# A change to a kernel

A Trainium2 kernel in Tile. Each change is traced through the code before it is run; then its result is given, and at the end why.

## The inputs

From the reference program:

~~~python
D_MODEL = 1024
BATCH = 1
SEQ = 256
DEPTH = 1
DEC_BATCH = 1
DEC_SEQ = 2048
PAST_LEN = 512
GRID_W = 64
EXPAND = 2
D_MIX = EXPAND * D_MODEL
D_SSD = D_MIX // 2
D_CONF = D_MIX - D_SSD
SSD_HEAD_DIM = 64
SSD_HEADS = D_SSD // SSD_HEAD_DIM
SSD_GROUPS = 2
HEADS_PER_GROUP = SSD_HEADS // SSD_GROUPS
D_STATE = 128
SSD_CONV_W = 5
SSD_CONV_CH = D_SSD + 2 * SSD_GROUPS * D_STATE
CHUNK = 128
N_DIR = 2
CONF_CONV_W = 31
EPS = 1e-6
I_Z = D_SSD
I_XBC = I_Z + SSD_CONV_CH
I_DT = I_XBC + N_DIR * SSD_HEADS
I_GA = I_DT + D_CONF
I_GB = I_GA + D_CONF
IN_COLS = I_GB + D_CONF
kernel_name = "hybrid_ssd_conformer_diffusion_step"
_drawn_inputs = setup_inputs
def setup_inputs(seed: int = 0) -> dict:
    key = jax.random.key(seed)
    ks = jax.random.split(key, 24)
    f32 = jnp.float32
    nrm = lambda k, shape, s: jax.random.normal(k, shape, f32) * s
    dt0 = jnp.exp(jax.random.uniform(ks[12], (DEPTH, N_DIR, SSD_HEADS), f32,
                                     np.log(1e-3).astype(np.float32), np.log(1e-1).astype(np.float32)))
    return {
        "x_prompt": nrm(ks[0], (BATCH, SEQ, D_MODEL), 1.0),
        "x_sample": nrm(ks[1], (DEC_BATCH, DEC_SEQ, D_MODEL), 1.0),
        "state_ssd": nrm(ks[2], (DEC_BATCH, DEPTH, N_DIR, SSD_HEADS, SSD_HEAD_DIM, D_STATE), 0.1),
        "c": nrm(ks[3], (DEC_BATCH, D_MODEL), 1.0),
        "c_ctx": nrm(ks[4], (D_MODEL,), 1.0),
        "w_mod": nrm(ks[5], (DEPTH, D_MODEL, 3 * D_MODEL), 0.2 * D_MODEL ** -0.5),
        "b_mod": nrm(ks[6], (DEPTH, 3 * D_MODEL), 0.02),
        "g_pre": 1.0 + nrm(ks[7], (DEPTH, D_MODEL), 0.1),
        "g_post": 1.0 + nrm(ks[8], (DEPTH, D_MODEL), 0.1),
        "w_in": nrm(ks[9], (DEPTH, D_MODEL, IN_COLS), D_MODEL ** -0.5),
        "ssd_conv_w": nrm(ks[10], (DEPTH, SSD_CONV_W, SSD_CONV_CH), SSD_CONV_W ** -0.5),
        "ssd_conv_b": nrm(ks[11], (DEPTH, SSD_CONV_CH), 0.01),
        "ssd_a_log": jnp.log(jax.random.uniform(ks[13], (DEPTH, N_DIR, SSD_HEADS), f32, 1.0, 16.0)),
        "ssd_dt_bias": dt0 + jnp.log(-jnp.expm1(-dt0)),
        "ssd_d": 1.0 + nrm(ks[14], (DEPTH, SSD_HEADS), 0.1),
        "ssd_norm_g": 1.0 + nrm(ks[15], (DEPTH, D_SSD), 0.1),
        "conf_conv_w": nrm(ks[16], (DEPTH, CONF_CONV_W, D_CONF), CONF_CONV_W ** -0.5),
        "conf_conv_b": nrm(ks[17], (DEPTH, D_CONF), 0.01),
        "conf_ln_g": 1.0 + nrm(ks[18], (DEPTH, D_CONF), 0.1),
        "conf_ln_b": nrm(ks[19], (DEPTH, D_CONF), 0.01),
        "w_out": nrm(ks[20], (DEPTH, D_MIX, D_MODEL), D_MIX ** -0.5),
    }
def setup_inputs(seed=0):
    import zlib
    import numpy as np
    out = dict(_drawn_inputs(seed))
    spreads = {}
    factors = {'state_ssd': 8.0,
     'g_post': 5.111,
     'ssd_conv_b': 3.146,
     'ssd_d': 7.882,
     'ssd_norm_g': 5.106,
     'conf_conv_b': 8.0,
     'conf_ln_g': 8.0,
     'conf_ln_b': 64.0}
    for name, (base, spread) in spreads.items():
        noise = np.random.default_rng([zlib.crc32(name.encode()), seed]).standard_normal(out[name].shape)
        drawn = base * np.exp(spread * noise) if base else spread * noise
        out[name] = __import__('jax').numpy.asarray(drawn.astype(out[name].dtype))
    for name, factor in factors.items():
        out[name] = (out[name] * factor).astype(out[name].dtype)
    return out
~~~

## The kernel

This version passes the check below. Parts that the changes do not touch are left out, as marked.

~~~python
from contextlib import ExitStack
import concourse.bass as bass
import concourse.tile as tile
from concourse import mybir
from concourse.masks import make_identity
from concourse._compat import with_exitstack
F32 = mybir.dt.float32
F32R = mybir.dt.float32r
BF16 = mybir.dt.bfloat16
AF = mybir.ActivationFunctionType
ALU = mybir.AluOpType
MUL, ADD, SUB, MAX, MIN = ALU.mult, ALU.add, ALU.subtract, ALU.max, ALU.min
PSUM = bass.MemoryType.PSUM
DRAM = bass.MemoryType.DRAM
P = 128
D = 1024
KT = D // P
NH = 16
HD = 64
NT = 18
NCTX = 2
LAT = 2048
EPS = 1e-6
HTILES = 9
BLK = 3
BN = BLK * P
NK1 = 6
Z0, XBC0, DT0, GA0, GB0, GS0 = 0, 1024, 2560, 2592, 3616, 4640
NCT = 12
# ... lines 30 to 35 left out
NEG = -1.0e30
LN_FLOOR = 2.0611536181902037e-09
def merge(a, na, b, nb):
    steps, x, y = [], 0, 0
    for _ in range(na + nb):
        if y * na >= x * nb and x < na or y >= nb:
            steps.append(a)
            x += 1
        else:
            steps.append(b)
            y += 1
# ... lines 47 to 53 stand in the diff
    nc = tc.nc
    V, S, G, T, DMA = nc.vector, nc.scalar, nc.gpsimd, nc.tensor, nc.sync
    const = ctx.enter_context(tc.tile_pool(name="const", bufs=1))
    psp = ctx.enter_context(tc.tile_pool(name="psum", bufs=1, space=PSUM))
    drp = ctx.enter_context(tc.tile_pool(name="dram", bufs=1, space=DRAM))
    def bank(tag, name):
        return psp.tile([P, 512], F32, tag=tag, name=name, bufs=4)
    def dram(name, shape):
        return drp.tile(shape, F32, tag=name, name=name)
    XB = [dram(f"xb{h}", [NCT * P, n]) for h, n in ((0, N1), (1, N2))]
    HALO = dram("halo", [NCT, P, 130])
    ZS = [dram(f"zs{h}", [D, HTILES * P]) for h in range(2)]
    GL = [dram(f"gl{j}", [P, NT * P]) for j in range(KT)]
    GS = [dram(f"gs{h}", [D, HTILES * P]) for h in range(2)]
    CVC = dram("cvc", [NCTX * P, D])
    CVL = dram("cvl", [LAT, D])
    YP = [dram(f"yp{i}", [P, D]) for i in range(NT)]
    ST = [dram(f"st{i}", [P, D]) for i in range(NT)]
# ... lines 72 to 74 left out
    def xb_slice(i, c0, n):
        h = 0 if i < 8 else 1
        off = i * P if i < 2 else (258 + (i - 2) * P if i < 8 else (i - 8) * P)
# ... lines 78 to 81 left out
    ident = const.tile([P, P], F32, name="ident")
# ... lines 83 to 87 left out
    ones = const.tile([P, P], F32, name="ones")
# ... lines 89 to 91 left out
    SH = const.tile([P, 2, KT], F32, name="SH")
    lnq = const.tile([P, 4, KT], F32, name="lnq")
# ... lines 94 to 97 left out
    b3 = lambda t: t.rearrange("p (h c) -> p h c", c=HD)
    bh = lambda t: t.unsqueeze(2).to_broadcast([P, 8, HD])
    def rstd_of(pool, ms, name):
        r = pool.tile([P, 1], F32, tag="rstd", name=name, bufs=4)
        G.tensor_tensor(r, ms, nhalf, ALU.pow)
        return r
# ... lines 104 to 109 left out
    def state_out(d, Ssrc, pool, tag, bufs):
        for g in range(2):
            ps = bank("ss", f"so{d}{g}")
            for c in range(4):
                T.transpose(ps[:, c * P:(c + 1) * P], Ssrc[g][:, c * P:(c + 1) * P], ident)
            so = pool.tile([P, 512], F32, tag=tag, name=f"son{d}{g}", bufs=bufs)
# ... lines 116 to 123 stand in the diff
            for c in range(4):
                T.transpose(ps[:, c * P:(c + 1) * P], st[:, 4 * g + c, :], ident)
            S.copy(Sdst[g], ps)
    ph_h = ExitStack()
    hp = ph_h.enter_context(tc.tile_pool(name="hp", bufs=1, side="right"))
    wp = ph_h.enter_context(tc.tile_pool(name="wp", bufs=1, side="right"))
    evp = ph_h.enter_context(tc.tile_pool(name="evp", bufs=1, side="right"))
    ph_a = ExitStack()
    pa = ph_a.enter_context(tc.tile_pool(name="pa", bufs=1))
    ph_c = ExitStack()
    cp = ph_c.enter_context(tc.tile_pool(name="cp", bufs=1, side="right"))
    def ev(name):
        return evp.tile([P, BN], F32, tag="ev", name=name, bufs=4)
    def big(name):
        return cp.tile([P, D], F32, tag="x4", name=name, bufs=2)
    def slab(name):
        return cp.tile([P, 1284], F32, tag="c5", name=name, bufs=4)
    rw = pa.tile([P, 64], F32, name="rw")
    DMA.dma_start(rw, rows[0:64].partition_broadcast(P))
    dcol = pa.tile([P, 8], F32, name="dcol")
# ... lines 144 to 146 left out
    nega = pa.tile([P, 32], F32, name="nega")
# ... lines 148 to 151 left out
    G.affine_select(triu, ones, pattern=[[1, P]], compare_op=ALU.is_ge, fill=0.0, base=0, channel_multiplier=-1)
    G.affine_select(tril, ones, pattern=[[-1, P]], compare_op=ALU.is_ge, fill=0.0, base=0, channel_multiplier=1)
# ... lines 154 to 157 left out
    wdt = pa.tile([P, KT, 32], F32, name="wdt")
    DMA.dma_start(wdt, w_in[:, DT0:DT0 + 32].rearrange("(k p) n -> p k n", p=P))
    DT = pa.tile([P, HTILES, 32], F32, name="DT")
    WB = pa.tile([P, NT, 32], F32, name="WB")
    WS = pa.tile([P, NT, 32], F32, name="WS")
    eTf = pa.tile([P, NT, NH], F32, name="eTf")
    Sf = [pa.tile([P, 512], F32, name=f"Sf{g}") for g in range(2)]
    sc = pa.tile([P, 2, 8], F32, name="sc")
    csl = cv[:, C_C:C_C + 16].rearrange("p (a k) -> p a k", k=8)
    S.activation(sc, csl, AF.Tanh, scale=0.5)
    V.tensor_scalar(sc, sc, 0.5, 0.5, MUL, ADD)
    V.tensor_tensor(sc, sc, csl, MUL)
    mps = [bank("mm", f"mps{n}") for n in range(4)]
    for k in range(KT):
        wm = [hp.tile([P, D], F32, tag=f"h{k % 3}{'ab'[n]}", name=f"wm{k}_{n}") for n in range(2)]
        for n in range(2):
            DMA.dma_start(wm[n], w_mod[k * P:(k + 1) * P, n * D:(n + 1) * D])
        for n in range(4):
            T.matmul(mps[n][0:2, :], sc[:, :, k], wm[n // 2][:, (n % 2) * 512:(n % 2 + 1) * 512],
                     start=(k == 0), stop=(k == KT - 1))
    mcol = bank("ss", "mcol")
    for q in range(16):
        m = ev(f"mr{q}")[0:2, :P]
        (V.tensor_copy if q % 2 else S.copy)(m, mps[q // 4][0:2, (q % 4) * P:(q % 4 + 1) * P])
        T.transpose(mcol[:, 2 * q:2 * q + 2], m, ident[0:2, 0:2])
    mc = mcol[:, 0:32].rearrange("p (s k a) -> p s a k", s=2, k=8)
    V.tensor_tensor(SH, mc[:, 0], cv[:, C_BSH:C_BSH + 8].unsqueeze(1).to_broadcast([P, 2, 8]), ADD)
# ... lines 185 to 194 stand in the diff
            DMA.dma_start(xt, xa[i * P:(i + 1) * P, :])
            junk = cp.tile([P, D], BF16, tag="junk", name=f"xj{i}", bufs=1)
# ... lines 197 to 225 stand in the diff
        for u in range(2):
            ks = slice(4 * u, 4 * u + 4)
            wr = wp.tile([P, 4, P], F32, tag="wr", name=f"wr{c0}_{len(wcols)}{u}", bufs=3)
            DMA.dma_start(wr, w_in[u * 512:(u + 1) * 512, c0:c0 + P].rearrange("(k p) n -> p k n", p=P))
            S.copy(wh[:, ks, :], wr)
            G.tensor_tensor(wl[:, ks, :], wr, wh[:, ks, :].bitcast(F32), SUB)
        return wh, wl
    wcols = []
    for half in range(2):
        wcols += [XBC0 + ct * P for ct in range(NCT)]
        for j in range(8):
            wcols += [GB0 + j * P, GA0 + j * P]
        wcols += [Z0 + j * P for j in range(8)] + [GS0 + j * P for j in range(8)]
    wq = []
    def next_w():
        while len(wq) < 3 and wcols:
            wq.append(load_w(wcols.pop(0)))
        return wq.pop(0)
    def mm_cm(ps, w, h):
        wh, wl = w
        hh, hl = h
        for k in range(KT):
# ... lines 248 to 253 stand in the diff
        ta, tb, tcx = slab(f"dta{half}"), slab(f"dtb{half}"), slab(f"dtc{half}")
        v = DT
        f3 = lambda t, o: t[:, o:o + n * 32].rearrange("p (i h) -> p i h", h=32)
        e, s, q, dt = f3(ta, 0), f3(ta, 288), f3(ta, 576), f3(ta, 864)
        s2, la, lc, tot = f3(tb, 0), f3(tb, 288), f3(tb, 576), f3(tb, 864)
        ld = f3(tcx, 0)
# ... lines 260 to 265 stand in the diff
        V.tensor_tensor(s2, s, s, MUL)
        V.tensor_scalar(q, s2, 1.0 / 15.0, None, MUL)
        for m in (13, 11, 9, 7, 5, 3):
            V.scalar_tensor_tensor(q, q, 1.0 / m, s2, ADD, MUL)
        V.scalar_tensor_tensor(q, q, 1.0, s, ADD, MUL)
# ... lines 271 to 277 stand in the diff
        yield
        pc = bank("ss", f"pc{half}")
# ... lines 280 to 288 stand in the diff
        S.activation(WS[:, sl, :], e, AF.Exp)
        S.activation(eTf[:, sl, :], tot[:, :, 0:NH], AF.Exp)
        S.activation(eTb[:, sl, :], tot[:, :, NH:32], AF.Exp)
        yield
        lcf = tb[:, 576:864]
        for a in range(3):
            w = min(4, n - 4 * a) * 32
            pl = bank("ss", f"pl{half}{a}")
            T.transpose(pl[:w, 0:P], lcf[:, a * P:a * P + w], ident)
            lr = ev(f"lr{half}{a}")
            V.tensor_copy(lr[:w, 0:P], pl[:w, 0:P])
            S.activation(lr[:w, P:2 * P], pl[:w, 0:P], AF.Exp)
# ... lines 301 to 307 stand in the diff
            G.memset(raw[:, 0:2], 0.0)
            G.memset(raw[:, 258:260], 0.0)
        else:
            DMA.dma_start(raw[:, 0:130], HALO[ct])
# ... lines 312 to 363 stand in the diff
            wg = big(f"wg{k}")
            DMA.dma_start(wg, w_mod[k * P:(k + 1) * P, 2 * D:3 * D])
            for a in range(2):
                if k == 0:
                    V.tensor_scalar(acc[a][:, :D], wg, sc[:, a, 0:1], None, MUL)
                else:
                    V.scalar_tensor_tensor(acc[a][:, :D], wg, sc[:, a, k:k + 1], acc[a][:, :D], MUL, ADD)
            yield
        br = [slab("bgr0")[0:1, :D], slab("bgr1")[0:1, :D]]
        DMA.dma_start(br[0], bg_row)
        DMA.dma_start(br[1], gp_row)
        for a in range(2):
            for n in range(2):
                ps = bank("ss", f"gp{a}{n}")
                cs = slice(n * 512, (n + 1) * 512)
                T.matmul(ps[0:1, :], ones[:, 0:1], acc[a][:, cs], start=True, stop=True)
                o = big(f"gr{a}{n}")[0:1, :512]
                V.tensor_tensor(o, ps[0:1, :], br[0][:, cs], ADD)
                V.tensor_tensor(o, o, br[1][:, cs], MUL)
                DMA.dma_start(GGD[a:a + 1, cs], o)
        yield
    def ctx_conv(j):
        g = big(f"cg{j}")
        G.memset(g[:, 0:15], 0.0)
        G.memset(g[:, 271:286], 0.0)
        DMA.dma_start(g[:, 15:271], GL[j][:, 0:256])
        yield
        acc = g[:, 512:768]
        w0 = C_CONFW + j * CW
        V.tensor_scalar(acc, g[:, 0:256], cv[:, w0:w0 + 1], cfb2[:, j:j + 1], MUL, ADD)
        for t in range(1, CW):
            V.scalar_tensor_tensor(acc, g[:, t:t + 256], cv[:, w0 + t:w0 + t + 1], acc, MUL, ADD)
            if t % 6 == 0:
                yield
        ps = bank("ss", f"cps{j}")
        for t in range(2):
            T.transpose(ps[:, t * P:(t + 1) * P], acc[:, t * P:(t + 1) * P], ident)
        o = g[:, 768:1024]
        S.mul(o, ps[:, :256], 0.5)
        DMA.dma_start(CVC[:, j * P:(j + 1) * P].rearrange("(t p) c -> p t c", p=P),
                      o.rearrange("p (t c) -> p t c", c=P))
        yield
    def lat_conv(j, lp, kbuf):
# ... lines 407 to 418 left out
        def expand(u):
            kt = kbuf[u % 2]
            for c4 in range(4):
                rs = slice(c4 * 32, (c4 + 1) * 32)
# ... lines 423 to 430 left out
        for u in range(4):
            kt = kbuf[u % 2]
            ps = bank("ss", f"cp{j}_{u}")
            for q in range(4):
                for h in range(2):
                    T.matmul(ps[h * 64:(h + 1) * 64, q * P:(q + 1) * P], x[:, h * 16 + u * 4 + q, :], kt[:, h * 4 + q, :],
# ... lines 437 to 439 left out
            yield
            V.scalar_tensor_tensor(vt[:, ::-1, u * 16:(u + 1) * 16].rearrange("p r c -> p c r"),
                                   ps.rearrange("p (c r) -> p c r", r=32), 0.5,
                                   cbb[:, u * 16:(u + 1) * 16].unsqueeze(2).to_broadcast([P, 16, 32]), MUL, ADD)
# ... lines 444 to 446 left out
        yield
    def pass_a(i):
        half, il = i // HTILES, i % HTILES
        xT = pa.tile([P, 8, P], F32, tag="xT", name=f"xT{i}", bufs=1)
        DMA.dma_start(xT, xb_slice(i, 0, 8))
        bc = pa.tile([P, 4, P], F32, tag="bc", name=f"bc{i}", bufs=2)
        DMA.dma_start(bc, xb_slice(i, 8, 4))
        el = None
        if i != 0:
            el = pa.tile([P, 8, P], F32, tag="el", name=f"el{i}", bufs=1)
            decay_rows(el, i, 0)
# ... lines 458 to 474 stand in the diff
        def mix(g, hq):
# ... lines 476 to 494 stand in the diff
            for t in range(4):
                h = hq * 4 + t
# ... lines 497 to 524 stand in the diff
            G.tensor_tensor(yg[g], xT[:, 4 * g:4 * g + 4, :],
                            dcol[:, 4 * g:4 * g + 4].unsqueeze(2).to_broadcast([P, 4, P]), MUL)
        def close(g):
            y = yg[g]
            V.tensor_tensor(y, y, py[g].rearrange("p (q l) -> p q l", l=P), ADD)
            if i != 0:
                G.tensor_tensor(y, y, po[g], ADD)
            DMA.dma_start(YP[i][:, g * 512:(g + 1) * 512], y.rearrange("p q l -> p (q l)"))
        load_lb(0, 0)
        yield
        pb = bank("ss", f"pb{i}")
        for g in range(2):
# ... lines 537 to 577 stand in the diff
        for a, _ in enumerate(blocks):
            want = min(total, -(-total * (a + 1) // n))
            while done < want:
                next(side[done], None)
                done += 1
        while done < total:
            next(side[done], None)
            done += 1
# ... lines 586 to 632 stand in the diff
    wo1 = ph_1.enter_context(tc.tile_pool(name="wo1", bufs=1))
    p1 = ph_1.enter_context(tc.tile_pool(name="p1", bufs=1))
    WH, WL = {}, {}
    def load_wo(k, pool, stage):
        wl = pool.tile([P, D], F32R, name=f"wol{k}", tag=f"wol{k}")
        wh = pool.tile([P, D], F32R, name=f"woh{k}", tag=f"woh{k}")
        wr = stage(k)
        DMA.dma_start(wr, w_out[k * P:(k + 1) * P, :])
        if k < 8:
            g = cv[:, C_NORMG + k:C_NORMG + k + 1]
            S.activation(wh, wr, AF.Copy, scale=g)
            V.scalar_tensor_tensor(wl, wr, g, wh.bitcast(F32), MUL, SUB)
        else:
            S.copy(wh, wr)
            V.tensor_tensor(wl, wr, wh.bitcast(F32), SUB)
        WH[k], WL[k] = wh, wl
    y8 = lambda t: t.rearrange("p (q l) -> p q l", l=P)
    Sb = [p1.tile([P, 512], F32, name=f"Sb{g}") for g in range(2)]
    def ytile(name):
        return p1.tile([P, 8, P], F32, tag="y", name=name, bufs=2)
    def ssd_pre(i, first):
        ct = p1.tile([P, 2, P], F32, tag="ct", name=f"ct{i}", bufs=1)
        DMA.dma_start(ct, xb_slice(i, 10, 2))
        y = ytile(f"y{i}")
        DMA.dma_start(y.rearrange("p q l -> p (q l)"), YP[i])
        z = p1.tile([P, 8, P], F32, tag="z", name=f"z{i}", bufs=1)
        DMA.dma_start(z, chan_slice(ZS, i))
        if not first:
            el = p1.tile([P, 8, P], F32, tag="el", name=f"elb{i}", bufs=1)
            decay_rows(el, i, 1)
        for g in range(2):
            gs = slice(4 * g, 4 * g + 4)
            st = p1.tile([P, 512], F32, tag="st", name=f"stl{i}{g}", bufs=1)
            DMA.dma_start(st, ST[i][:, g * 512:(g + 1) * 512])
            if not first:
                po = bank("ss", f"qo{i}{g}")
                for q in range(4):
                    T.matmul(po[:, q * P:(q + 1) * P], Sb[g][:, q * P:(q + 1) * P], ct[:, g, :], start=True, stop=True)
                V.tensor_tensor(el[:, gs, :], el[:, gs, :], y8(po), MUL)
                V.tensor_tensor(y[:, gs, :], y[:, gs, :], el[:, gs, :], ADD)
                G.tensor_tensor(b3(Sb[g]), b3(Sb[g]), bh(eTb[:, i, g * 8:(g + 1) * 8]), MUL)
                G.tensor_tensor(Sb[g], Sb[g], st, ADD)
            else:
                V.tensor_copy(Sb[g], st)
        V.tensor_tensor(y, y, z, MUL)
        S.activation(z, y, AF.Square)
        G.tensor_tensor(z[:, 0:4, :], z[:, 0:4, :], z[:, 4:8, :], ADD)
        G.tensor_tensor(z[:, 0:2, :], z[:, 0:2, :], z[:, 2:4, :], ADD)
        G.tensor_tensor(z[:, 0, :], z[:, 0, :], z[:, 1, :], ADD)
        return y, z
    def ssd_norm(i, yz):
        y, z = yz
        pm = bank("ss", f"pm{i}")
        T.matmul(pm[:, 0:1], z[:, 0, :], ones[:, 0:1], start=True, stop=True)
        ms = p1.tile([P, 1], F32, tag="ms", name=f"yms{i}", bufs=2)
        V.tensor_scalar(ms, pm[:, 0:1], 1.0 / D, 4.0 * EPS, MUL, ADD)
        r = rstd_of(p1, ms, f"yr{i}")
        return y, r, pm
    def ssd_scale(i, yrp):
        y, r, pm = yrp
        T.matmul(pm[:, P:2 * P], r.to_broadcast([P, P]), ident, start=True, stop=True)
# ... lines 694 to 711 stand in the diff
    for k in range(NK1, 16):
        load_wo(k, wo2, lambda k: p2.tile([P, D], F32, tag=("o", "xr")[k % 2], name=f"wst{k}", bufs=1))
    gg = {}
    def load_gg(a):
# ... lines 716 to 718 left out
    def conf_pre(i):
        n = p2.tile([P, D], F32, tag="cn", name=f"cn{i}", bufs=1)
        DMA.dma_start(n, CVC[i * P:(i + 1) * P, :] if i < 2 else CVL[(i - 2) * P:(i - 1) * P, :])
        bs = p2.tile([P, 12], F32, tag="bs", name=f"bs{i}", bufs=2)
        for h in range(2):
            V.bn_stats(bs[:, 6 * h:6 * h + 6], n[:, h * 512:(h + 1) * 512])
        mv = p2.tile([P, 2], F32, tag="mv", name=f"mv{i}", bufs=2)
        V.bn_aggr(mv, bs)
        V.tensor_scalar(mv[:, 1:2], mv[:, 1:2], EPS, None, ADD)
        r = rstd_of(p2, mv[:, 1:2], f"cr{i}")
        V.tensor_scalar(n, n, mv[:, 0:1], r, SUB, MUL)
        return n
    def conf_post(i, n):
        gs = p2.tile([P, 8, P], F32, tag="gs", name=f"gsl{i}", bufs=1)
        DMA.dma_start(gs, chan_slice(GS, i))
        ph = p2.tile([P, 8, P], F32R, tag="ph", name=f"ph{i}", bufs=1)
        pl = p2.tile([P, 8, P], F32R, tag="pl", name=f"pl{i}", bufs=1)
        for g in range(2):
            ps = bank("ss", f"ct{i}{g}")
            th = p2.tile([P, 4, P], F32, tag="th", name=f"th{i}{g}", bufs=1)
# ... lines 739 to 753 left out
    def out_part(pso, hl, k0, k1):
        a, b = hl
        for k in range(k0, k1):
            for m, (lhs, w) in enumerate(((a, WH[k]), (a, WL[k]), (b, WH[k]))):
                for n in range(2):
                    T.matmul(pso[n], lhs[:, k % 8, :], w[:, n * 512:(n + 1) * 512],
                             start=(k == 0 and m == 0), stop=(k == 15 and m == 2))
    def finish(i, pso):
        x = p2.tile([P, D], F32, tag="xr", name=f"xr{i}", bufs=1)
        DMA.dma_start(x, xa[i * P:(i + 1) * P, :])
        o = p2.tile([P, D], F32, tag="o", name=f"o{i}", bufs=1)
        ms = p2.tile([P, 2], F32, tag="ms2", name=f"oms{i}", bufs=2)
        for n in range(2):
            S.activation(o[:, n * 512:(n + 1) * 512], pso[n], AF.Square, accum_out=ms[:, n:n + 1])
        V.tensor_tensor(ms[:, 0:1], ms[:, 0:1], ms[:, 1:2], ADD)
        V.tensor_scalar(ms[:, 0:1], ms[:, 0:1], 1.0 / D, EPS, MUL, ADD)
        r = rstd_of(p2, ms[:, 0:1], f"or{i}")
        g = gg[1 if i < NCTX else 0]
        for n in range(2):
            cs = slice(n * 512, (n + 1) * 512)
            V.scalar_tensor_tensor(o[:, cs], pso[n], r, g[:, cs], MUL, MUL)
        V.tensor_tensor(o, o, x, ADD)
        dst = y_ctx[i * P:(i + 1) * P, :] if i < NCTX else y_lat[(i - NCTX) * P:(i - NCTX + 1) * P, :]
        DMA.dma_start(dst, o)
    load_gg(0)
    n = conf_pre(order[0])
    yh = {order[0]: yt}
    pso = {}
    def banks(i):
        pso[i] = [bank("mm", f"op{i}_{q}") for q in range(2)]
    i, j = order[0], order[1]
    banks(i)
    yz = ssd_pre(j, False)
    out_part(pso[i], yh[i], 0, 4)
    yr = ssd_norm(j, yz)
    out_part(pso[i], yh[i], 4, 8)
    yh[j] = ssd_scale(j, yr)
# ... lines 791 to 814 stand in the diff
        finish(i, pso[i])
    state_out(1, Sb, p1, "st", 1)
    ph_1.close()
_SHAPES = [((NCTX * P, D), "float32"), ((LAT, D), "float32"), ((2, NH, HD, P), "float32")]
def kernel(**inputs):
    import numpy as np
    import concourse.bacc as _bacc
    from concourse.bass_utils import run_bass_kernel_spmd as _run
    a = {k: np.asarray(v) for k, v in inputs.items()}
    chan = lambda v, n: v.reshape(n, P).T
    cols = np.concatenate(
        [
            a["ssd_conv_w"][0].T.reshape(NCT, P, 5).transpose(1, 0, 2).reshape(P, NCT * 5),
            chan(a["ssd_conv_b"][0], NCT),
# ... lines 829 to 832 left out
            a["conf_conv_w"][0].T.reshape(8, P, CW).transpose(1, 0, 2).reshape(P, 8 * CW),
# ... lines 834 to 861 left out
    args = [nc.dram_tensor(k, v.shape, mybir.dt.from_np(v.dtype), kind="ExternalInput").ap() for k, v in arrays.items()]
    for i, (shape, dtype) in enumerate(_SHAPES):
        args.append(nc.dram_tensor(f"out_{i}", shape, mybir.dt.from_np(np.dtype(dtype)), kind="ExternalOutput").ap())
# ... lines 865 to 869 left out
~~~

## The check

Each version is built for the chip and then run in the instruction-level simulator with its race detector on. The run must end, and the outputs must be finite and agree with the reference within bounds. A version can fail by a data race, a semaphore race, a deadlock, NaN or inf, wrong values, a read of memory that it has not written, or a refusal by the build. The simulator fills memory that was never written with NaN and refuses most reads of bytes that still belong to an earlier tile. Tile gives a tile its slot at its first write; tiles of one tag take their slots in the order in which the code first writes them, while other ready work may be reordered; a deadlock over slots is found when the kernel is built.

## Change 1, to the kernel above

~~~diff
--- before.py
+++ after.py
@@ -47,7 +47,7 @@
     return steps
 def take(gen, n):
     for _ in range(n):
-        yield next(gen)
+        yield next(gen, None)
 @with_exitstack
 def backbone_kernel(ctx, tc, xa, xt_in, cols, rows, wconv, conf_b, gp_row, bg_row, state0, w_mod, w_in, w_out,
                     y_ctx, y_lat, new_state):
@@ -116,8 +116,7 @@
             S.copy(so, ps)
             DMA.dma_start(new_state[d, g * 8:(g + 1) * 8].rearrange("(c h) p n -> (h p) c n", h=2),
                           so.rearrange("p (c n) -> p c n", n=P))
-    def state_in(d, Sdst, pool, tag, bufs):
-        st = pool.tile([P, 8, P], F32, tag=tag, name=f"sti{d}", bufs=bufs)
+    def state_in(d, Sdst, st):
         DMA.dma_start(st, state0[d].rearrange("(c h) p n -> (h p) c n", h=2))
         for g in range(2):
             ps = bank("ss", f"si{d}{g}")
@@ -185,10 +184,11 @@
     V.tensor_tensor(S1, mc[:, 1], cv[:, C_BSC:C_BSC + 8].unsqueeze(1).to_broadcast([P, 2, 8]), ADD)
     V.tensor_scalar(S1, S1, 1.0, None, ADD)
     V.tensor_tensor(S1, S1, cv[:, C_GPRE:C_GPRE + 8].unsqueeze(1).to_broadcast([P, 2, 8]), MUL)
-    def hprep(b):
+    def hprep(b, out):
         hh = hp.tile([P, KT, BN], F32R, tag=f"h{b % 3}a", name=f"hh{b}")
         hl = hp.tile([P, KT, BN], F32R, tag=f"h{b % 3}b", name=f"hl{b}")
-        pr = bank("ss", f"pr{b}")
+        out.append((hh, hl))
+        rs = []
         for t in range(BLK):
             i = b * BLK + t
             xt = big(f"xin{i}")
@@ -197,29 +197,42 @@
             ms = evp.tile([P, 1], F32, tag="ms", name=f"ms{i}", bufs=3)
             S.activation(junk, xt, AF.Square, accum_out=ms)
             V.tensor_scalar(ms, ms, 1.0 / D, EPS, MUL, ADD)
-            r = rstd_of(evp, ms, f"xr{i}")
-            T.matmul(pr[:, t * P:(t + 1) * P], r.to_broadcast([P, P]), ident, start=True, stop=True)
+            rs.append(rstd_of(evp, ms, f"xr{i}"))
+        yield
+        pr = bank("ss", f"pr{b}")
+        for t in range(BLK):
+            T.matmul(pr[:, t * P:(t + 1) * P], rs[t].to_broadcast([P, P]), ident, start=True, stop=True)
         pd = bank("ss", f"pd{b}")
+        ts = {}
+        def split(k):
+            t = ts.pop(k)
+            q = k % 4
+            T.matmul(pd[q * 32:(q + 1) * 32, :BN], wdt[:, k, :], t, start=(k < 4), stop=(k >= 4))
+            V.tensor_copy(hh[:, k, :], t)
+            (V if k % 4 == 3 else G).tensor_tensor(hl[:, k, :], t, hh[:, k, :].bitcast(F32), SUB)
         for k in range(KT):
-            t = ev(f"ht{b}_{k}")
+            t = ts[k] = ev(f"ht{b}_{k}")
             DMA.dma_start(t, xt_in[k * P:(k + 1) * P, b * BN:(b + 1) * BN])
             V.tensor_tensor(t, t, pr[:, :BN], MUL)
             parts = ((0, 256, 1), (256, BN, 0)) if b == 0 else ((0, BN, 0),)
             for c0, c1, a in parts:
                 S.activation(t[:, c0:c1], t[:, c0:c1], AF.Identity, bias=SH[:, a, k:k + 1], scale=S1[:, a, k:k + 1])
-            q = k % 4
-            T.matmul(pd[q * 32:(q + 1) * 32, :BN], wdt[:, k, :], t, start=(k < 4), stop=(k >= 4))
-            V.tensor_copy(hh[:, k, :], t)
-            (V if k % 2 else G).tensor_tensor(hl[:, k, :], t, hh[:, k, :].bitcast(F32), SUB)
+            if k > 0:
+                split(k - 1)
+            yield
+        split(KT - 1)
+        yield
         d4 = ev(f"d4_{b}")
         S.copy(d4, pd[:, :BN])
+        yield
         pt = bank("ss", f"pdt{b}")
         for t in range(BLK):
             T.transpose(pt[:, t * P:(t + 1) * P], d4[:, t * P:(t + 1) * P], ident)
+        yield
         t0 = (b % BLK) * BLK
         V.tensor_reduce(DT[:, t0:t0 + BLK, :], pt[:, :BN].rearrange("p (t q h) -> p t h q", t=BLK, q=4),
                         mybir.AxisListType.X, ADD)
-        return hh, hl
+        yield
     def load_w(c0):
         wl = wp.tile([P, KT, P], F32R, tag="wl", name=f"wl{c0}_{len(wcols)}", bufs=3)
         wh = wp.tile([P, KT, P], F32R, tag="wh", name=f"wh{c0}_{len(wcols)}", bufs=3)
@@ -248,6 +261,7 @@
             T.matmul(ps[:, :BN], wh[:, k, :], hh[:, k, :], start=(k == 0), stop=False)
             T.matmul(ps[:, :BN], wh[:, k, :], hl[:, k, :], start=False, stop=False)
             T.matmul(ps[:, :BN], wl[:, k, :], hh[:, k, :], start=False, stop=(k == KT - 1))
+            yield
     def dt_post(half):
         n = HTILES
         sl = slice(half * n, half * n + n)
@@ -260,6 +274,7 @@
         V.tensor_tensor(v, v, rw[:, 0:32].unsqueeze(1).to_broadcast([P, n, 32]), ADD)
         V.scalar_tensor_tensor(e, v, -1.0, v, MUL, MAX)
         S.activation(e, e, AF.Exp, scale=-1.0)
+        yield
         V.tensor_scalar(s, e, 2.0, None, ADD)
         V.reciprocal(s, s)
         V.tensor_tensor(s, s, e, MUL)
@@ -271,7 +286,9 @@
         V.tensor_scalar(dt, v, 0.0, None, MAX)
         V.scalar_tensor_tensor(dt, q, 2.0, dt, MUL, ADD)
         V.tensor_scalar(ld, dt, LN_FLOOR, None, MAX)
+        yield
         S.activation(ld, ld, AF.Ln)
+        yield
         V.tensor_scalar(e, v, 20.0, 0.0, ADD, MIN)
         V.tensor_tensor(ld, ld, e, ADD)
         V.tensor_tensor(la, dt, nega.unsqueeze(1).to_broadcast([P, n, 32]), MUL)
@@ -280,9 +297,11 @@
         pt = bank("ss", f"pt{half}")
         for d, mat in ((0, triu), (1, tril)):
             T.matmul(pc[:, d * n * NH:(d + 1) * n * NH], mat, la[:, :, d * NH:(d + 1) * NH], start=True, stop=True)
+        T.matmul(pt[:, 0:n * 32], ones, la, start=True, stop=True)
+        yield
+        for d in range(2):
             V.tensor_copy(lc[:, :, d * NH:(d + 1) * NH],
                           pc[:, d * n * NH:(d + 1) * n * NH].rearrange("p (i h) -> p i h", h=NH))
-        T.matmul(pt[:, 0:n * 32], ones, la, start=True, stop=True)
         V.tensor_copy(tot, pt[:, 0:n * 32].rearrange("p (i h) -> p i h", h=32))
         V.tensor_tensor(WB[:, sl, :], ld, lc, SUB)
         V.tensor_tensor(e, WB[:, sl, :], tot, ADD)
@@ -301,7 +320,7 @@
             DMA.dma_start(LT[half][a * P:a * P + w, :], lr[:w, 0:P])
             DMA.dma_start(EL[half][a * P:a * P + w, :], lr[:w, P:2 * P])
         yield
-    def xbc_unit(half, ct, hb):
+    def xbc_unit(half, ct, hb, tails):
         w = next_w()
         raw = slab(f"raw{half}_{ct}")
         if half == 0:
@@ -312,52 +331,80 @@
             G.memset(raw[:, 1282:1284], 0.0)
         for b in range(BLK):
             ps = bank("mm", f"xp{half}_{ct}_{b}")
-            mm_cm(ps, w, hb[b])
+            yield from mm_cm(ps, w, hb[b])
             if half == 0 and b == 0:
                 S.copy(raw[:, 2:258], ps[:, 0:256])
                 S.copy(raw[:, 260:388], ps[:, 256:384])
             else:
                 o = (4 if half == 0 else 130) + b * BN
                 S.copy(raw[:, o:o + BN], ps[:, 0:BN])
-            yield
+        tails.append(conv5(half, ct, raw))
+    def conv5(half, ct, raw):
         n = N1 if half == 0 else N2
         a = slab(f"cva{half}_{ct}")
-        th = slab(f"cvt{half}_{ct}")
         S.activation(a[:, :n], raw[:, 0:n], AF.Identity, bias=cwh[:, C_CONVB + ct:C_CONVB + ct + 1],
                      scale=cwh[:, ct * 5:ct * 5 + 1])
+        if half == 0:
+            DMA.dma_start(HALO[ct], raw[:, 1026:1156])
+        yield
         for t in range(1, 5):
             V.scalar_tensor_tensor(a[:, :n], raw[:, t:t + n], cwh[:, ct * 5 + t:ct * 5 + t + 1], a[:, :n], MUL, ADD)
-        S.activation(th[:, :n], a[:, :n], AF.Tanh)
-        V.scalar_tensor_tensor(a[:, :n], th[:, :n], 1.0, a[:, :n], ADD, MUL)
+        yield
+        S.activation(raw[:, :n], a[:, :n], AF.Tanh)
+        yield
+        V.scalar_tensor_tensor(a[:, :n], raw[:, :n], 1.0, a[:, :n], ADD, MUL)
         DMA.dma_start(XB[half][ct * P:(ct + 1) * P, :], a[:, :n])
-        if half == 0:
-            DMA.dma_start(HALO[ct], raw[:, 1026:1156])
-        yield
+        yield
+    def xbc_phase(half, hb, prep, dtp):
+        tails = []
+        def tail_step():
+            if tails and next(tails[0], 0) == 0:
+                tails.pop(0)
+                if tails:
+                    next(tails[0], 0)
+        first = [xbc_unit(half, ct, hb, tails) for ct in range(2)]
+        for b in range(BLK):
+            for u in first:
+                for _ in range(8):
+                    next(u)
+                    if b < BLK - 1:
+                        next(prep, None)
+        for u in first:
+            next(u, None)
+        m = 0
+        for _ in chain(xbc_unit(half, ct, hb, tails) for ct in range(2, NCT)):
+            m += 1
+            if m % 5 == 0:
+                tail_step()
+            if m % 14 == 7:
+                next(dtp, None)
+        while tails:
+            tail_step()
+            next(dtp, None)
+        for _ in dtp:
+            pass
     def gab_unit(half, j, hb):
         wb = next_w()
         wa = next_w()
         for b in range(BLK):
             pg = bank("mm", f"gb{half}_{j}_{b}")
-            mm_cm(pg, wb, hb[b])
+            yield from mm_cm(pg, wb, hb[b])
             th = ev(f"gth{half}_{j}_{b}")
             S.activation(th, pg[:, :BN], AF.Tanh, scale=0.5)
-            yield
             pa_ = bank("mm", f"ga{half}_{j}_{b}")
-            mm_cm(pa_, wa, hb[b])
+            yield from mm_cm(pa_, wa, hb[b])
             V.scalar_tensor_tensor(th, th, 1.0, pa_[:, :BN], ADD, MUL)
             o = (half * BLK + b) * BN
             DMA.dma_start(GL[j][:, o:o + BN], th)
-            yield
     def silu_unit(half, c0, dst, j, hb):
         w = next_w()
         for b in range(BLK):
             ps = bank("mm", f"sp{half}_{c0}_{j}_{b}")
-            mm_cm(ps, w, hb[b])
+            yield from mm_cm(ps, w, hb[b])
             th = ev(f"sth{half}_{c0}_{j}_{b}")
             S.activation(th, ps[:, :BN], AF.Tanh, scale=0.5)
             V.scalar_tensor_tensor(th, th, 1.0, ps[:, :BN], ADD, MUL)
             DMA.dma_start(dst[half][j * P:(j + 1) * P, b * BN:(b + 1) * BN], th)
-            yield
     def gate_rows():
         acc = [slab(f"gacc{a}") for a in range(2)]
         for k in range(KT):
@@ -458,17 +505,19 @@
         E = {}
         def load_lb(g, hq):
             for d in range(2):
-                lb = pa.tile([P, 4, P], F32, tag=f"lb{d}", name=f"lb{i}{g}{hq}{d}", bufs=3 - d)
+                lb = pa.tile([P, 4, P], F32, tag=f"lb{d}", name=f"lb{i}{g}{hq}{d}", bufs=4)
                 r0 = il * 32 + d * NH + g * 8 + hq * 4
                 DMA.dma_start(lb.rearrange("p h l -> p (h l)"),
                               LT[half][r0:r0 + 4, :].rearrange("h l -> (h l)").partition_broadcast(P))
                 E[g, hq, d] = lb
+        def mask(g, hq):
+            for d in range(2):
+                sg = 1 - 2 * d
+                G.affine_select(E[g, hq, d], E[g, hq, d], pattern=[[0, 4], [sg, P]], compare_op=ALU.is_ge, fill=NEG,
+                                base=0, channel_multiplier=-sg)
         def decay(g, hq):
             for d in range(2):
                 lb = E[g, hq, d]
-                sg = 1 - 2 * d
-                G.affine_select(lb, lb, pattern=[[0, 4], [sg, P]], compare_op=ALU.is_ge, fill=NEG, base=0,
-                                channel_multiplier=-sg)
                 c = d * NH + g * 8 + hq * 4
                 for h in range(4):
                     S.activation(lb[:, h, :], lb[:, h, :], AF.Exp, bias=WB[:, i, c + h:c + h + 1])
@@ -476,19 +525,20 @@
             a = E[g, hq, 0]
             V.tensor_tensor(a, a, E[g, hq, 1], ADD)
             V.tensor_tensor(a, a, cb[:, g, :].unsqueeze(1).to_broadcast([P, 4, P]), MUL)
-        xt, py, pst, po = {}, {}, {}, {}
+        xt, px, py, pst, po = {}, {}, {}, {}, {}
         def x_in(g):
-            px = bank("ss", f"px{i}{g}")
+            px[g] = bank("ss", f"px{i}{g}")
             for c in range(4):
-                T.transpose(px[:, c * P:(c + 1) * P], xT[:, 4 * g + c, :], ident)
+                T.transpose(px[g][:, c * P:(c + 1) * P], xT[:, 4 * g + c, :], ident)
+        def x_out(g):
             xt[g] = pa.tile([P, 512], F32, tag="xt", name=f"xt{i}{g}", bufs=2)
-            S.copy(xt[g], px)
+            S.copy(xt[g], px[g])
         xw = {}
         def weigh(g):
             for d in range(2):
                 xw[g, d] = pa.tile([P, 512], F32, tag="xw", name=f"xw{i}{g}{d}", bufs=2)
                 c = d * NH + g * 8
-                G.tensor_tensor(b3(xw[g, d]), b3(xt[g]), bh(WS[:, i, c:c + 8]), MUL)
+                V.tensor_tensor(b3(xw[g, d]), b3(xt[g]), bh(WS[:, i, c:c + 8]), MUL)
         def diag(g, hq):
             if hq == 0:
                 py[g] = bank("ss", f"py{i}{g}")
@@ -497,28 +547,28 @@
                 j, q = h % 2, h // 2
                 T.matmul(py[g][j * HD:(j + 1) * HD, q * P:(q + 1) * P], xt[g][:, h * HD:(h + 1) * HD],
                          E[g, hq, 0][:, t, :], start=True, stop=True)
-        def states(g):
+        def off(g):
             if i != 0:
                 po[g] = bank("ss", f"po{i}{g}")
                 for q in range(4):
                     T.matmul(po[g][:, q * P:(q + 1) * P], Sf[g][:, q * P:(q + 1) * P], bc[:, 2 + g, :],
                              start=True, stop=True)
-            for d in range(2):
-                p = bank("ss", f"pst{i}{g}{d}")
-                T.matmul(p, bt[:, g, :], xw[g, d], start=True, stop=True)
-                if d == 1:
-                    sb = pa.tile([P, 512], F32, tag="sb", name=f"sb{i}{g}", bufs=1)
-                    S.copy(sb, p)
-                    DMA.dma_start(ST[i][:, g * 512:(g + 1) * 512], sb)
-                elif i != 0:
-                    G.tensor_tensor(b3(Sf[g]), b3(Sf[g]), bh(eTf[:, i, g * 8:(g + 1) * 8]), MUL)
-                    V.tensor_tensor(Sf[g], Sf[g], p, ADD)
-                else:
-                    V.tensor_copy(Sf[g], p)
+        def state(g, d):
+            pst[g, d] = bank("ss", f"pst{i}{g}{d}")
+            T.matmul(pst[g, d], bt[:, g, :], xw[g, d], start=True, stop=True)
+        def carry(g):
             if i != 0:
+                G.tensor_tensor(b3(Sf[g]), b3(Sf[g]), bh(eTf[:, i, g * 8:(g + 1) * 8]), MUL)
                 w = pa.tile([P, 4, P], F32, tag="yo", name=f"yo{i}{g}", bufs=1)
                 V.tensor_tensor(w, po[g].rearrange("p (q l) -> p q l", l=P), el[:, 4 * g:4 * g + 4, :], MUL)
                 po[g] = w
+                V.tensor_tensor(Sf[g], Sf[g], pst[g, 0], ADD)
+            else:
+                V.tensor_copy(Sf[g], pst[g, 0])
+        def keep(g):
+            sb = pa.tile([P, 512], F32, tag="sb", name=f"sb{i}{g}", bufs=1)
+            S.copy(sb, pst[g, 1])
+            DMA.dma_start(ST[i][:, g * 512:(g + 1) * 512], sb)
         yg = {}
         def skip(g):
             yg[g] = pa.tile([P, 4, P], F32, tag="yg", name=f"yg{i}{g}", bufs=2)
@@ -537,41 +587,72 @@
             T.transpose(pb[:, g * P:(g + 1) * P], bc[:, g, :], ident)
         for g in range(2):
             T.matmul(pb[:, (2 + g) * P:(3 + g) * P], bc[:, g, :], bc[:, 2 + g, :], start=True, stop=True)
+        x_in(0)
+        mask(0, 0)
+        load_lb(0, 1)
+        yield
         bt = pa.tile([P, 2, P], F32, tag="bt", name=f"bt{i}", bufs=1)
         cb = pa.tile([P, 2, P], F32, tag="cb", name=f"cb{i}", bufs=1)
         S.copy(bt, pb[:, 0:256])
         S.copy(cb, pb[:, 256:512])
-        x_in(0)
+        x_out(0)
         decay(0, 0)
-        load_lb(0, 1)
+        x_in(1)
+        mask(0, 1)
+        load_lb(1, 0)
         yield
         weigh(0)
         mix(0, 0)
+        x_out(1)
         decay(0, 1)
-        x_in(1)
-        load_lb(1, 0)
+        mask(1, 0)
+        skip(0)
+        load_lb(1, 1)
         yield
         diag(0, 0)
-        states(0)
+        off(0)
+        state(0, 0)
         mix(0, 1)
         decay(1, 0)
-        skip(0)
-        load_lb(1, 1)
+        mask(1, 1)
+        skip(1)
         yield
         diag(0, 1)
+        state(0, 1)
+        carry(0)
         weigh(1)
         mix(1, 0)
         decay(1, 1)
+        yield
+        diag(1, 0)
+        off(1)
+        state(1, 0)
+        keep(0)
         close(0)
-        yield
-        diag(1, 0)
-        states(1)
         mix(1, 1)
-        skip(1)
         yield
         diag(1, 1)
+        state(1, 1)
+        carry(1)
+        yield
+        keep(1)
         close(1)
         yield
+        if i == NCTX - 1:
+            state_out(0, Sf, pa, "yo", 1)
+            state_in(0, Sf, big("sti0").rearrange("p (q n) -> p q n", n=P))
+            yield
+    def scan(tiles):
+        gens = [pass_a(i) for i in tiles]
+        live, t = [], 0
+        while gens or live:
+            if gens and t % 6 == 0:
+                live.append(gens.pop(0))
+            for g in list(live):
+                if next(g, 0) == 0:
+                    live.remove(g)
+            t += 1
+            yield
     def interleave(blocks, side, n):
         done = 0
         total = len(side)
@@ -586,47 +667,44 @@
     def chain(gens):
         for g in gens:
             yield from g
-    def state_swap():
-        state_out(0, Sf, pa, "yo", 1)
-        state_in(0, Sf, pa, "xT", 1)
-        yield
+    def run(gen):
+        for _ in gen:
+            pass
+    def post(half):
+        return chain([gab_unit(half, j, hb) for j in range(8)] + [silu_unit(half, Z0, ZS, j, hb) for j in range(8)]
+                     + [silu_unit(half, GS0, GS, j, hb) for j in range(6)])
     hb = []
-    first = [xbc_unit(0, ct, hb) for ct in range(3)]
+    run(hprep(0, hb))
+    xbc_phase(0, hb, chain([hprep(1, hb), hprep(2, hb)]), dt_post(0))
+    extra = chain([gate_rows()] + [ctx_conv(j) for j in range(8)])
+    interleave(post(0), merge(scan(range(8)), 51, extra, 9 + 8 * 7), 90 * 8)
+    hb2 = []
+    last = [silu_unit(0, GS0, GS, 6, hb), silu_unit(0, GS0, GS, 7, hb)]
+    prep = hprep(3, hb2)
     for b in range(BLK):
-        hb.append(hprep(b))
-        for u in first:
-            next(u)
-    for u in first:
-        next(u, None)
-    interleave(chain(xbc_unit(0, ct, hb) for ct in range(3, NCT)), [dt_post(0)] * 3, 9)
-    blocks = chain([gab_unit(0, j, hb) for j in range(8)] + [silu_unit(0, Z0, ZS, j, hb) for j in range(8)]
-                   + [silu_unit(0, GS0, GS, j, hb) for j in range(8)])
-    scan = chain([pass_a(0), pass_a(1), state_swap()] + [pass_a(i) for i in range(2, 8)])
-    extra = chain([gate_rows()] + [ctx_conv(j) for j in range(8)])
-    interleave(blocks, merge(scan, 57, extra, 9 + 8 * 7), 96)
-    hb = []
-    first = [xbc_unit(1, ct, hb) for ct in range(3)]
-    for b in range(BLK):
-        hb.append(hprep(b + BLK))
-        for u in first:
-            next(u)
-    for u in first:
-        next(u, None)
-    interleave(chain(xbc_unit(1, ct, hb) for ct in range(3, NCT)), [dt_post(1)] * 3, 9)
+        for u in last:
+            for _ in range(8):
+                next(u)
+                if b > 0:
+                    next(prep, None)
+    for u in last:
+        run(u)
+    run(prep)
+    hb = hb2
+    xbc_phase(1, hb, chain([hprep(4, hb), hprep(5, hb)]), dt_post(1))
     ph_c.close()
     ph_l = ExitStack()
     lp = ph_l.enter_context(tc.tile_pool(name="lp", bufs=1, side="right"))
     kbuf = [lp.tile([P, 8, P], F32, name=f"kbuf{u}") for u in range(2)]
     for u in range(2):
         G.memset(kbuf[u], 0.0)
-    blocks = chain([gab_unit(1, j, hb) for j in range(8)] + [silu_unit(1, Z0, ZS, j, hb) for j in range(8)]
-                   + [silu_unit(1, GS0, GS, j, hb) for j in range(8)])
-    scan = chain([pass_a(i) for i in range(8, NT)])
+    blocks = chain([post(1), silu_unit(1, GS0, GS, 6, hb), silu_unit(1, GS0, GS, 7, hb)])
     extra = chain([lat_conv(j, lp, kbuf) for j in range(8)])
-    for a in range(8):
-        next(blocks)
-    last = []
-    interleave(take(blocks, 76), merge(scan, 70, extra, 8 * 7), 76)
+    sc_ = scan(range(8, NT))
+    interleave(take(blocks, 64), [sc_] * 8, 64)
+    interleave(take(blocks, 74 * 8), merge(sc_, 55, extra, 8 * 6), 74 * 8)
+    run(sc_)
+    run(extra)
     ph_l.close()
     ph_a.close()
     ph_1 = ExitStack()
@@ -694,18 +772,23 @@
         V.tensor_tensor(y, y, pm[:, P:2 * P].unsqueeze(1).to_broadcast([P, 8, P]), MUL)
         return ssd_hl(i, y)
     def ssd_hl(i, y):
-        yh = p1.tile([P, 8, P], F32R, tag="yh", name=f"yh{i}", bufs=1)
-        yl = p1.tile([P, 8, P], F32R, tag="yl", name=f"yl{i}", bufs=1)
+        yh = p1.tile([P, 8, P], F32R, tag="yh", name=f"yh{i}", bufs=2)
+        yl = p1.tile([P, 8, P], F32R, tag="yl", name=f"yl{i}", bufs=2)
         S.copy(yh, y)
         V.tensor_tensor(yl, y, yh.bitcast(F32), SUB)
         return yh, yl
     for k in range(NK1):
         load_wo(k, wo1, lambda k: ytile(f"wst{k}").rearrange("p q l -> p (q l)"))
-    state_in(1, Sb, p1, "z", 1)
+    state_in(1, Sb, p1.tile([P, 8, P], F32, tag="z", name="sti1", bufs=1))
     order = list(range(NT - 1, NCTX - 1, -1)) + [1, 0]
-    for _ in blocks:
-        pass
-    yt = ssd_scale(order[0], ssd_norm(order[0], ssd_pre(order[0], False)))
+    i = order[0]
+    run(take(blocks, 32))
+    yz = ssd_pre(i, False)
+    run(take(blocks, 24))
+    yr = ssd_norm(i, yz)
+    run(take(blocks, 16))
+    yt = ssd_scale(i, yr)
+    run(blocks)
     ph_h.close()
     p2 = ph_1.enter_context(tc.tile_pool(name="p2", bufs=1))
     wo2 = ph_1.enter_context(tc.tile_pool(name="wo2", bufs=1, side="right"))
@@ -791,24 +874,24 @@
     for a, i in enumerate(order):
         pt = conf_post(i, n)
         nxt = order[a + 1] if a + 1 < NT else None
-        if a < 2 and nxt is not None:
-            if a == 0:
-                banks(nxt)
-                out_part(pso[nxt], yh[nxt], 0, 8)
-        if a > 1:
+        if a == 0:
+            banks(nxt)
+            out_part(pso[nxt], yh[nxt], 0, 8)
+        elif a > 1:
             banks(i)
-            out_part(pso[i], yh[i], 0, 4)
+            out_part(pso[i], yh[i], 0, 3)
         if a > 0 and nxt is not None:
             yz = ssd_pre(nxt, nxt == NCTX - 1)
+        if nxt is not None:
+            n = conf_pre(nxt)
         if a > 1:
-            out_part(pso[i], yh[i], 4, 8)
+            out_part(pso[i], yh[i], 3, 8)
+        out_part(pso[i], pt, 8, 10)
         if a > 0 and nxt is not None:
             yr = ssd_norm(nxt, yz)
-        out_part(pso[i], pt, 8, 12)
+        out_part(pso[i], pt, 10, 12)
         if a > 0 and nxt is not None:
             yh[nxt] = ssd_scale(nxt, yr)
-        if nxt is not None:
-            n = conf_pre(nxt)
         out_part(pso[i], pt, 12, 16)
         if i == 1:
             load_gg(1)
~~~

### Trace

1. Inventory, in the diff's order.
 - `take` gains a default for `next`.
 - `state_in` now gets its tile `st` from the caller.
 - `hprep` becomes a generator: tags `h{b%3}a/b`, PSUM tag `ss` for `pr`, `pd`, `pt`, and `split` lagging one k.
 - `mm_cm` yields after each k.
 - `dt_post` gains yields, and `pt` is computed before the copies.
 - `xbc_unit` hands its convolution to the new `conv5`, with `raw` reused as the tanh target. `xbc_phase` is new. Tag `c5` is touched.
 - `gab_unit` and `silu_unit` yield inside `mm_cm`.
 - `pass_a`: `lb0`/`lb1` take 4 slots, `mask` is split from `decay`, `x_out`, `off`, `state`, `carry` and `keep` are split out, and `weigh` moves to V.
 - `scan` overlaps tiles. The driver is rewritten, `yh`/`yl` get 2 slots, and the output loop is reordered.

2. `hprep` in the driver. It yields 1 + 8 + 1 + 1 + 1 + 1 = 13 times. `xbc_phase` calls `next(prep, None)` 16 times at b = 0 and 16 at b = 1. Before b = 1, `hprep(1)` has used 13 calls and `hprep(2)` 3, so `hb[1]` exists and is fully written. Before b = 2, 32 calls cover the 26 needed. Thus `hb[2]` and all of `DT` are traced before any reader.

3. Does `split(k - 1)` read a tile already recycled? `ts` holds at most two `ev` tiles, and the tag has 4 slots. In `pd`, quadrant q gets `start` at k = q and accumulates at k = q + 4. The Trainium skill's PSUM page says zero regions are per bank and quadrant, so the four open groups stay apart.

4. Weights. `next_w` keeps 3 queued and pops one. Two interleaved units make a fourth load wait on the first weight's release. The units' own matmuls need only weights 1 and 2, already loaded, so the fourth load simply waits. The order 12 XBC, 8 GB/GA pairs, 8 Z, 8 GS matches `xbc_phase`, `post`, then `last` with GS 6 and 7.

5. `hprep(3)` against half 0's readers of `h0a`. Each `last` unit runs 8 `next` calls at b = 0, which traces all 24 matmuls on `hb[0]`. The first `next(prep, None)` comes only at b = 1, so the old tile's readers precede the new tile's write.

6. Now `c5`: `slab` reads `tag="c5", ..., bufs=4`, and the diff leaves it so. Its users in `xbc_phase` are `raw` per unit, `a` per `conv5`, and `ta`, `tb`, `tcx` in `dt_post`. Can five be needed together?

 The first two units write raw0 and raw1. Their convolutions are not traced there: `next(u, None)` only ends in `tails.append(conv5(half, ct, raw))`. Each unit from ct = 2 on gives 3 × 8 = 24 yields, counted by m.
 - m = 1: raw2 is written (`G.memset(raw[:, 0:2], 0.0)`). Live: raw0, raw1, raw2.
 - m = 5: `tail_step` starts conv5 of ct 0, and `S.activation(a[:, :n], raw[:, 0:n], ...)` writes a0, the fourth tile.
 - m = 7: `dt_post` segment 1 writes `e`, a view of `ta`. Fifth tile in order.
 - m = 10, 15, 20: conv5 of ct 0 goes through the taps, the tanh, and the last multiply with the `XB` DMA. raw0 and a0 have no later accessor.
 - m = 21: segment 2 runs `V.tensor_tensor(s2, s, s, MUL)`, first write of `tb` (sixth), and `V.tensor_scalar(ld, dt, LN_FLOOR, None, MAX)`, first write of `tcx` (seventh).
 - m = 25: unit 3 writes raw3 (eighth), then `tail_step` exhausts conv5 of ct 0, pops it and starts conv5 of ct 1, writing a1 (ninth).

7. Slot assignment by that order. raw0, raw1, raw2 and a0 fill the four slots. `ta` waits for conv5 of ct 0, which needs no new slab and can be scheduled earlier, so `ta` gets one freed slot and `tb` the other. Slots now hold raw1, raw2, `ta`, `tb`. `tcx` needs a fifth.

8. Can any of those four be released first?
 - raw1: its remaining accessors are conv5 of ct 1, whose first instruction reads raw1 and writes a1. a1 is ninth, behind `tcx` and raw3 in the same tag.
 - raw2: its convolution writes a2, later still.
 - `ta`: `e` is written again by `V.tensor_tensor(e, WB[:, sl, :], tot, ADD)` and read by the Exp into `WS`. `WB` comes from `V.tensor_tensor(WB[:, sl, :], ld, lc, SUB)`, and `ld` lives in `tcx`.
 - `tb`: `tot` is read by that same instruction on `e`, so its last accessors also lie behind `ld`.

 Does reordering other ready work open it? No: every route to a free slot passes through writing `tcx`, or through a1 and a2, which come after `tcx` in the tag. Even the eighth tile, raw3, stands before a1.

9. Does the earlier form show that the constants allow this? There the whole convolution sat inside each unit, so the earlier raws were released before `dt_post` began. Live slabs were one raw plus `ta`, `tb`, `tcx`, four exactly. The unit's `a` could wait while the rest of `dt_post`, needing no new slab, ran ahead. The deferred tails add a second waiting raw, and `tcx` now arrives while two raws are held. The counts agree with `bufs=4` passing before and failing here.

10. Remaining places, briefly.
 - `ss` in overlapped `scan` tiles also has 4 banks shared with `extra`, but it comes after this phase.
 - `V.tensor_tensor` in `weigh` has two SBUF inputs starting at partition 0, which is legal.
 - `Sf` written by `state_in` and read by later tiles is ordered by Tile.
 - `lb` grows by 6 KiB and `yh`/`yl` by 8 KiB per partition. The totals cannot be formed because pool contents are left out.

11. Weighing. The `c5` cycle in half 0 follows from fixed trace positions (m = 21 before m = 25) and holds on every schedule that keeps the tag's write order. Slot scheduling would meet it when the kernel is built. A space refusal is only conceivable, with no count behind it. The forecast is a deadlock over slots: `tcx` waits for raw1 or raw2, these wait for a1, and a1 waits behind `tcx`.

Verdict before the run: it deadlocks (chance of passing: 4 in 100).

### Result

The version deadlocked.

~~~text
DeadlockException: Deadlock detected!
Tile wg2_2040 (needed by I-2041, InstDMACopy from kernel.py::412) is waiting for a slot of tag 'x4' of pool 'cp' (bufs=2); all of that tag's slots are held by wg0_1949, wg1_1974.
Tile dtc0_838 (needed by I-910, InstTensorScalarPtr from kernel.py::288) is waiting for a slot of tag 'c5' of pool 'cp' (bufs=4); all of that tag's slots are held by dta0_836, dtb0_837, raw0_1_551, raw0_2_808.
Tile wh1920_80_1142 (needed by I-1145, InstTensorCopy from kernel.py::243) is waiting for a slot of tag 'wh' of pool 'wp' (bufs=3); all of that tag's slots are held by wh1536_83_799, wh1664_82_922, wh1792_81_1028.
Tile wr2048_791_1279 (needed by I-1280, InstDMACopy from kernel.py::242) is waiting for a slot of tag 'wr' of pool 'wp' (bufs=3); all of that tag's slots are held by wr1920_800_1143, wr1920_801_1147, wr2048_790_1275.
Tile xp0_4_1_1075 (needed by I-1076, InstMatmult from kernel.py::261) is waiting for a slot of tag 'mm' of pool 'psum' (bufs=4); all of that tag's slots are held by xp0_3_0_934, xp0_3_1_968, xp0_3_2_998, xp0_4_0_1040.
Tile lb1000_2415 (needed by I-2416, InstDMACopy from kernel.py::510) is waiting for a slot of tag 'lb0' of pool 'pa' (bufs=4); all of that tag's slots are held by lb0000_1925, lb0010_2015, lb0100_2090, lb0110_2164.
Tile lb1001_2417 (needed by I-2418, InstDMACopy from kernel.py::510) is waiting for a slot of tag 'lb1' of pool 'pa' (bufs=4); all of that tag's slots are held by lb0001_1927, lb0011_2017, lb0101_2092, lb0111_2166.
Tile el2_2988 (needed by I-2989, InstDMACopy from kernel.py::109) is waiting for a slot of tag 'el' of pool 'pa' (bufs=1); all of that tag's slots are held by el1_2412.
If the tiles on a line above must be live at the same time, raise bufs= for their tag or give some of them another tag.
  line 948, in kernel: with tile.TileContext(nc) as tc:
~~~

## Trying a fix

Steps 6 to 8 found it: `dtc0_838` waits for a `c5` slot (bufs=4) held by `dta0_836`, `dtb0_837`, `raw0_1_551` and `raw0_2_808`. The repair takes `tcx` out of `c5`; its only view, `ld`, is 288 columns and fits the 384 of an `ev` tile.

~~~diff
--- before.py
+++ after.py
@@ -266,5 +266,5 @@
         n = HTILES
         sl = slice(half * n, half * n + n)
-        ta, tb, tcx = slab(f"dta{half}"), slab(f"dtb{half}"), slab(f"dtc{half}")
+        ta, tb, tcx = slab(f"dta{half}"), slab(f"dtb{half}"), ev(f"dtc{half}")
         v = DT
         f3 = lambda t, o: t[:, o:o + n * 32].rearrange("p (i h) -> p i h", h=32)
~~~

After conv5 of ct 0, `c5` holds raw1, raw2, `ta` and `tb`. `dt_post` then needs no further slab, so it finishes and frees two slots for raw3 and a1; later at most three raws and one a are live. In `ev`, `ld` is last read before the three `lr` tiles appear, and the `hprep` tiles precede it. No space is added by the patch. The remaining risk is the change's own growth of `lb` and `yh`/`yl`, or a fault in the overlapped scan. Chance of passing: 76 in 100.

The patched version passed the check.

The run confirms that taking `tcx` out of `c5` cures the fault, for the check alone, as the patched version was not run on a chip. It adds no ordering instruction. Given up: `ld` holds one of the four `ev` slots, and raw3 still waits until `dt_post` releases `ta` or `tb`, so that overlap is limited. The space and `scan` risks of the forecast did not show. Half 1 shares the mended line.

## Why change 1 failed

The rule that decides is the stated one: tiles of one tag are first written in code order, so a holder whose release needs a later tile of its tag can never make room for an earlier one. Other ready work may be reordered, but not past that.

Before the change the first three units' convolutions stood before `dt_post` in the code, and each later unit ran its own convolution before the next unit wrote its raw tile, so one raw and the three `dt_post` slabs made four.

On a chip. The build stops while the instructions are being ordered, so no program exists and nothing reaches a chip.

The trace in hindsight. The forecast was right. Steps 6 to 8 decided it: the order at m = 5, 7, 21 and 25 recounts correctly.

One phrase of step 8 is false: "its last accessors also lie behind `ld`", said of `tb`. The last accessors in the code are the transposes of `lcf`, which do not need `ld`; what holds `tb` is the read of `lc` in the `WB` subtraction and the read of `tot` in the `e` addition. The conclusion stands.

Step 9's four-slab count for the earlier form recounts. The result settles the doubt over reordering: none freed a slot. The space totals that step 10 left open rested on left-out lines; the message reports no space refusal, and the patched version, which keeps the larger `lb` and `yh`/`yl`, passes.

To carry over. When a change defers the consumer of a tile into a queue of generators, list that tag's first writes in code order with every holder's remaining accessors, and check that wherever a first write finds every slot held, at least one holder can be released without that tile or a later one of the same tag.
